# A change to a kernel

A Trainium2 kernel in raw Bass. Each change is traced through the code before it is run; then its result is given, and at the end why.

## The inputs

From the reference program:

~~~python
D_MODEL = 1024
BATCH = 1
SEQ = 256
DEPTH = 1
ROPE_THETA = 10000.0
NORM_EPS = 1e-6
Q_BLOCK = 128
MLA_HEADS = 8
MLA_NOPE_DIM = 64
MLA_ROPE_DIM = 32
MLA_QK_DIM = MLA_NOPE_DIM + MLA_ROPE_DIM
MLA_V_DIM = 64
MLA_Q_LORA = 768
MLA_KV_LORA = 256
MLA_WIDTH = MLA_HEADS * MLA_V_DIM
DIFF_HEADS = 4
DIFF_HEAD_DIM = 64
DIFF_V_DIM = 2 * DIFF_HEAD_DIM
DIFF_WIDTH = DIFF_HEADS * DIFF_V_DIM
N_BRANCHES = 2
IN_WIDTH = MLA_Q_LORA + MLA_KV_LORA + MLA_ROPE_DIM + 3 * DIFF_WIDTH + N_BRANCHES * D_MODEL
N_EXPERTS = 32
TOP_K = 4
D_EXPERT = D_MODEL
SWIGLU_ALPHA = 1.702
SWIGLU_LIMIT = 7.0
kernel_name = 'hybrid_mla_diffattn_gated_moe'
~~~

The reference program's inputs, by name, type and shape:

~~~text
x: float32 [1, 256, 1024]
attn_norm: float32 [1, 1024]
w_in: float32 [1, 1024, 4640]
mla_q_lat_norm: float32 [1, 768]
mla_kv_lat_norm: float32 [1, 256]
mla_w_uq: float32 [1, 768, 768]
mla_w_ukv: float32 [1, 256, 1024]
mla_q_norm: float32 [1, 96]
mla_k_norm: float32 [1, 96]
diff_q_norm: float32 [1, 64]
diff_k_norm: float32 [1, 64]
diff_lambda_q1: float32 [1, 64]
diff_lambda_k1: float32 [1, 64]
diff_lambda_q2: float32 [1, 64]
diff_lambda_k2: float32 [1, 64]
diff_subln: float32 [1, 128]
w_branch_mla: float32 [1, 512, 1024]
w_branch_diff: float32 [1, 512, 1024]
w_out: float32 [1, 1024, 1024]
ffn_norm: float32 [1, 1024]
w_router: float32 [1, 1024, 32]
b_router: float32 [1, 32]
w_mlp1: float32 [1, 32, 1024, 2048]
b_mlp1: float32 [1, 32, 2048]
w_mlp2: float32 [1, 32, 1024, 1024]
b_mlp2: float32 [1, 32, 1024]
~~~

## The kernel

This version passes the check below. Parts that the changes do not touch are left out, as marked.

~~~python
import math
from contextlib import ExitStack
import numpy as np
import concourse.bass as bass
from concourse import mybir
F32 = mybir.dt.float32
F32R = mybir.dt.float32r
I32 = mybir.dt.int32
ALU = mybir.AluOpType
ACT = mybir.ActivationFunctionType
AX = mybir.AxisListType
P = 128
SEQ, D = 256, 1024
NM = SEQ // P
KD = D // P
# ... lines 16 to 18 left out
Q_LORA, KV_LORA = 768, 256
KQ, KKV = Q_LORA // P, KV_LORA // P
# ... lines 21 to 24 left out
E, TOP_K, F = 32, 4, D
# ... lines 26 to 28 left out
PAIRS = E // 2
JOBS = ROUNDS * PAIRS
COLS = ROUNDS * E + 2
O_Q, O_KV = 0, Q_LORA
# ... lines 33 to 35 left out
HALF = 512
RING, SLOT = 12, 2048
HEAD_RING = 8
BUFFERS = RING - 1 - HEAD_RING
HEAD_HOMES, HI_HOMES = (0, 1, 2, 3, 6, 7, 8, 9), (4, 5, 10)
DOUBLE, QUAD = 2 * SLOT, 4 * SLOT
EXTRA = 2
WIDE = RING // 2 + EXTRA
QUADS = WIDE // 2
# ... lines 45 to 51 stand in the diff
FRONT, LAST = FRONT_PAIRS * JOB_CHUNKS, (PAIRS - FRONT_PAIRS) // 2
assert CYCLE % WIDE == 0 and max(ONCE) < FRONT - WIDE and FRONT_PAIRS + 2 * LAST + 1 == PAIRS
BIG = 1e30
QKA_ORDER = (0, 4, 1, 5, 2, 6, 3, 7)
# ... lines 56 to 70 left out
HEAD = head_chunks()
NHEAD = len(HEAD)
FREE_AT = NHEAD - 6, NHEAD - 4, NHEAD - 3, NHEAD - 2, NHEAD, NHEAD
HALF_FREE = {3: NHEAD - 5, 4: NHEAD - 4, 5: NHEAD - 3, 6: NHEAD - 1}
SPLIT = [n for n, c in enumerate(HEAD) if c[0] not in ("w_uq", "w_ukv")]
# ... lines 76 to 101 left out
HEAD_AT = [P * sum(nk * cols for _, _, nk, _, cols in HEAD[:n]) for n in range(NHEAD)]
def chunk_index(matrix, k, c0):
    return next(n for n, (w, k0, nk, c, _) in enumerate(HEAD) if (w, c) == (matrix, c0) and k0 <= k < k0 + nk)
def build(nc, x, x_turned, g_turned, q_lat_norm, kv_lat_norm, b1, b2, head_w, expert_q, rows, out):
    ctx = ExitStack()
    with ctx:
        def sb(name, cols, dt=F32, parts=P):
            return ctx.enter_context(nc.sbuf_tensor(name, [parts, cols], dt))
        sems = {}
        def sem(name):
            if name not in sems:
                sems[name] = ctx.enter_context(nc.semaphore(name))
            return sems[name]
        with nc.sbuf_tensor("ring_s", [P, RING * SLOT], F32R) as ring_s, \
             nc.sbuf_tensor("feat_s", [P, KD * SEQ], F32R) as feat_s, \
# ... lines 117 to 123 left out
        tok_r = sb("tok_r", NM * D)
# ... lines 125 to 138 left out
        v3 = lambda t, a: t.rearrange("p (a b) -> p a b", a=a)
        acc = v3(acc_r[:], NM)
        xn, xT_raw = v3(tok_r[:], NM), v3(tok_r[:], KD)
        featT = v3(feat_s[:], KD), v3(ring_s[:, (RING - 1) * SLOT:RING * SLOT], KD)
# ... lines 143 to 169 left out
        y_sb = late_r[:, DOUBLE:DOUBLE + D]
        fold = sb("fold", E)
        ident, before, ones = sb("ident", P), sb("before", P), sb("ones", P)
# ... lines 173 to 193 left out
        bank = [ctx.enter_context(nc.psum_tensor(f"bank{i}", [P, HALF], F32)) for i in range(8)]
        landed = [sem(f"landed{s}") for s in range(WIDE + len(ONCE))]
        head_landed = [sem(f"head_landed{s}") for s in range(HEAD_RING)]
        ring_used = sem("ring_used")
        extra = [pool_r[:, 0:DOUBLE], pool_r[:, DOUBLE:2 * DOUBLE]]
        once = [gate_r[:], qkT_r[:], late_r[:, 0:DOUBLE]]
        def head_slot(n, cols=SLOT):
            s = HEAD_HOMES[n % HEAD_RING]
            return ring[:, s * SLOT:s * SLOT + cols]
# ... lines 203 to 207 left out
        def split_views(n):
            _, _, nk, _, cols = HEAD[n]
            lo = HEAD_HOMES[n % HEAD_RING] * SLOT
            lo = ring_s[:, lo:lo + nk * cols]
            if n == NHEAD - 2:
                return tok_s[:, 0:nk * cols], lo
            hi = HI_HOMES[(n if n < NHEAD - 2 else n - 2) % BUFFERS] * SLOT
            return ring_s[:, hi:hi + nk * cols], lo
# ... lines 216 to 218 left out
        def load_expert_chunk(eng, n, c, pair):
            half = slice(c % 2 * DOUBLE, (c % 2 + 1) * DOUBLE)
            eng.dma_start(slot(n), expert_q[pair, c // 2, :, half]).then_inc(landed[slot_of(n)], 16)
# ... lines 222 to 225 left out
        tab_v = tab.rearrange("p (m c) -> p m c", m=NM)
        rope_d = qkT_r[:, 3 * D:3 * D + HALF].rearrange("p (m h j c) -> p m h j c", m=NM, h=2, j=4)
        rope_a = qkT_r[:, 3 * D + HALF:3 * D + HALF + HALF // 2].rearrange("p (m h j c) -> p m h j c", m=NM, h=2, j=4)
        nope_gain = qkT_r[:, 3 * D + HALF + HALF // 2:3 * D + HALF + HALF // 2 + NOPE]
# ... lines 230 to 246 stand in the diff
                if n == 6:
                    sp.dma_start(g_qlat, gain(q_lat_norm, Q_LORA)).then_inc(sem("lat_gain_landed"), 16)
                    sp.dma_start(g_kvlat, gain(kv_lat_norm, KV_LORA)).then_inc(sem("lat_gain_landed"), 16)
                if n == 7:
# ... lines 251 to 257 stand in the diff
                part = slice(c % 2 * DOUBLE + a * SLOT, c % 2 * DOUBLE + (a + 1) * SLOT)
                sp.dma_start(slot(n)[:, a * SLOT:(a + 1) * SLOT], expert_q[pair, c // 2, :, part])\
                  .then_inc(landed[slot_of(n)], 16)
            firsts = [n for n in range(NHEAD, NHEAD + FRONT) if n - NHEAD not in ONCE]
            firsts.insert(0, firsts.pop(WIDE - 1))
            for n in firsts:
                place, s_ = ring_place(n), slot_of(n)
                if place >= WIDE:
                    before_n = next(i for i in range(NHEAD, n) if i - NHEAD not in ONCE and ring_place(i) == place - WIDE)
                    if n in HALVED:
                        sp.wait_ge(sem("half_used"), place - WIDE + 1)
                        load_half(n, 0)
                    sp.wait_ge(ring_used, before_n + 1)
                elif s_ == 0:
                    sp.wait_ge(sem("valued"), HD + HA)
                elif s_ == 1:
                    sp.wait_ge(sem("qka_turned"), HA)
                    sp.wait_ge(sem("o_turned"), 4)
                else:
                    if n in HALVED:
                        sp.wait_ge(ring_used, HALF_FREE[s_])
                        load_half(n, 0)
                    sp.wait_ge(ring_used, FREE_AT[s_ - EXTRA])
# ... lines 281 to 284 left out
            def load_pair(i, pair, cycle):
                for c in range(0, JOB_CHUNKS, 2):
                    at = (i * JOB_CHUNKS + c) // 2
                    sp.wait_ge(ring_used, CYCLE * cycle + NHEAD + FRONT + 2 * at + 1 - WIDE + 1)
                    sp.dma_start(quad(at), expert_q[pair, c // 2]).then_inc(landed[quad_slot(at)], 16)
# ... lines 290 to 294 left out
            for c in range(PIECES[0][0]):
                sp.wait_ge(ring_used, NHEAD + FRONT + CYCLE * LAST + c - WIDE + 1)
                half = slice(c % 2 * DOUBLE, (c % 2 + 1) * DOUBLE)
                sp.dma_start(end_home(c), expert_q[PAIRS - 1, c // 2, :, half]).then_inc(landed[end_slot(c)], 16)
            for q, (c, k, nk) in enumerate(PIECES):
                if k == 0:
                    sp.wait_ge(ring_used, NHEAD + FRONT + CYCLE * LAST + c - WIDE + 1)
# ... lines 302 to 304 left out
            sp.wait_ge(sem("counted"), 1)
            most = sp.value_load(fullest_i[0:1, 0:1], min_val=0, max_val=SEQ)
            for i in range(2 * NM):
                m, c = i % 2, slice((i // 2) * HALF, (i // 2 + 1) * HALF)
                sp.wait_ge(sem("acc_added"), 4 * (PAIRS - 1) + i + 1)
                sp.dma_start(out[m * P:(m + 1) * P, c], acc[:, m, c]).then_inc(sem("stored"), 16)
            sp.wait_ge(sem("stored"), 16 * 2 * NM)
            with sp.If(most > SLOTS):
                for c in range(PIECES[0][0], JOB_CHUNKS, 2):
                    sp.sem_inc(landed[end_slot(c)], 16)
                with sp.Fori(1, ROUNDS) as r:
                    with sp.If(most > r * SLOTS):
                        with sp.Fori(0, PAIRS // 2) as j:
                            load_pair(1, 2 * j, r * (PAIRS // 2) + j - (FRONT_PAIRS + 1) // 2)
                            load_pair(0, 2 * j + 1, r * (PAIRS // 2) + j - FRONT_PAIRS // 2)
                        sp.wait_ge(sem("rounds_added"), r)
                        for m in range(NM):
                            sp.dma_start(out[m * P:(m + 1) * P, :], acc[:, m]).then_inc(sem("stored"), 16)
                        sp.wait_ge(sem("stored"), 16 * 2 * NM + 16 * NM * r)
# ... lines 324 to 332 stand in the diff
            pool.memset(weight[:], 0.0).then_inc(sem("const_set"), 1)
            pool.memset(fold[:], 0.0).then_inc(sem("const_set"), 1)
            pool.wait_ge(sem("const_set"), 8)
            pool.affine_select(out=ident[:], in_=ident[:], compare_op=ALU.not_equal, fill=1.0, base=0,
                               pattern=[[-1, P]], channel_multiplier=1).then_inc(sem("ident_ready"), 1)
# ... lines 338 to 342 left out
            for q in range(4):
                pool.affine_select(out=fold[:], in_=fold[:], compare_op=ALU.not_equal, fill=1.0, base=-E * q,
                                   pattern=[[-1, E]], channel_multiplier=1).then_inc(sem("const_set"), 1)
                pool.wait_ge(sem("const_set"), 9 + q)
# ... lines 347 to 378 left out
            for m in range(NM):
# ... lines 380 to 383 left out
                pool.tensor_tensor(t4[:, :, NOPE:NOPE + quarter], a, b, ALU.subtract).then_inc(sem("qka_scaled"), 1)
                pool.tensor_tensor(t4[:, :, NOPE + quarter:], c, d, ALU.add).then_inc(sem("qka_scaled"), 1)
# ... lines 386 to 409 left out
        def _(pe):
            def turn(dst, src, rows=P):
                return pe.transpose(dst, src, ident[0:rows, 0:rows])
            def split_part(banks, n, ks, ms=range(NM)):
                name, k0, nk, _, cols = HEAD[n]
# ... lines 415 to 421 stand in the diff
                        for left, right in ((0, hi), (0, lo), (1, hi)):
                            mm = pe.matmul(banks[m][:, 0:cols], featT[left][:, first + k, m * P:(m + 1) * P], right[:, k - k0, :],
                                           start=(k == 0 and left == 0 and right is hi),
                                           stop=(k == kmax - 1 and left == 1), skip_group_check=True)
                if ks[-1] == k0 + nk - 1 and ms[-1] == NM - 1:
                    mm.then_inc(ring_used, 1)
                elif ks[-1] == kmax - 1 and (name, HEAD[n][3]) == ("w_out", HALF):
                    mm.then_inc(sem("h_first"), 1)
# ... lines 430 to 438 stand in the diff
                return bank[2 * (u % 4)], bank[2 * (u % 4) + 1]
# ... lines 440 to 449 stand in the diff
                b = unit(4 + m)
                pe.wait_ge(sem("lat_ready"), 2 * (m + 1))
                for k in range(KQ + KKV):
                    src = qlat[:, m, k * P:(k + 1) * P] if k < KQ else kvlat[:, m, (k - KQ) * P:(k - KQ + 1) * P]
                    mm = turn(b[k // 4][:, (k % 4) * P:(k % 4 + 1) * P], src)
# ... lines 455 to 460 left out
            def up_part(b, n, k, first, m, c, at, ends):
                hi, lo = (v3(v, HEAD[n][2]) for v in split_views(n))
                for left, right in ((0, hi), (0, lo), (1, hi)):
                    mm = pe.matmul(b, latT[left][:, k, m * P:(m + 1) * P], right[:, at, c],
                                   start=(first and left == 0 and right is hi), stop=(ends and left == 1),
                                   skip_group_check=True)
                return mm
            for i, n in enumerate(UP[:-1]):
# ... lines 469 to 473 left out
                mm.then_inc(ring_used, 1)
# ... lines 475 to 480 left out
            mm.then_inc(ring_used, 1)
# ... lines 482 to 488 left out
            def diff_scores(i):
                if i:
                    pe.wait_ge(sem("scored"), 2 * i)
                for m in range(NM):
                    for a in range(2):
                        half = slice(a * DD, (a + 1) * DD)
                        mm = pe.matmul(bank[a][:, m * P:(2 * m + 1) * P], dqkT[half, i, m * P:(m + 1) * P],
                                       dqkT[half, SUB // 2 + i, 0:(m + 1) * P], start=(m == 0), stop=True,
                                       skip_group_check=True)
                        if m == NM - 1:
                            mm.then_inc(sem("scores"), 1)
            def scores(s):
                pe.wait_ge(sem("scored"), s - 1)
                for m in range(NM):
                    q = qkaT[0:QK_A, s - SUB, m * P:(m + 1) * P]
                    k = qkaT[0:QK_A, HA + s - SUB, 0:(m + 1) * P]
                    mm = pe.matmul(bank[s % 2][:, m * P:(2 * m + 1) * P], q, k, start=(m == 0), stop=True,
                                   skip_group_check=True)
# ... lines 507 to 652 left out
            def logits(m):
                pe.wait_ge(sem("partial_copied"), m + 1)
                pe.matmul(bank[5][:, m * E:(m + 1) * E], partial[:, m * P:(m + 1) * P], fold[:],
                          start=True, stop=True, skip_group_check=True).then_inc(sem("logits"), 1)
# ... lines 657 to 665 left out
            def start_u(f, j, start=True):
                pe.wait_ge(sem("pick_ready"), j + 1)
                for g in range(2):
                    q = slice((2 * g + f) * E, (2 * g + f + 1) * E)
                    pe.matmul(bank[2 * f + g][:], pick[q].rearrange("p e s -> p (e s)"), b1_sb[q, :],
                              start=start, stop=False, skip_group_check=True)
            split_part((bank[2], bank[3]), n + 2, range(KD // 2), (0,))
            split_part((bank[2], bank[3]), n + 3, range(KD // 2, KD - 2), (0,))
            split_part((bank[2], bank[3]), n + 3, range(KD - 2, KD), (0,))
# ... lines 675 to 681 stand in the diff
                    for left, right in ((0, hi), (0, lo), (1, hi)):
                        mm = pe.matmul(bank[1 if a else 3][:, 0:HALF // 2], featT[left][:, k, P:], right[:, k - HEAD[chunk][1], cols],
                                       start=(k == 0 and left == 0 and right is hi), stop=(k == KD - 1 and left == 1),
                                       skip_group_check=True)
# ... lines 686 to 688 left out
            mm.then_inc(ring_used, 1)
# ... lines 690 to 695 left out
            part_logits(1, slice(0, P)).then_inc(sem("partials"), 1)
# ... lines 697 to 701 left out
            last_quarter(n + 3, range(KD - 2, KD), 1).then_inc(ring_used, 1)
# ... lines 703 to 714 left out
            part_logits(1, slice(P, SEQ)).then_inc(sem("partials"), 1)
# ... lines 716 to 727 left out
            def count_tokens():
                for m in range(NM):
                    mm = pe.matmul(bank[3][:, 0:E], ones[:], chosen_v[:, m], start=(m == 0), stop=(m == 1),
                                   skip_group_check=True)
# ... lines 732 to 745 left out
            def pair_arrive(i, cycle, c, end=False):
# ... lines 747 to 754 left out
                elif c % 2 == 0:
                    laps = JOB_CHUNKS // QUADS
                    pe.wait_ge(landed[quad_slot(at)], 16 * laps * cycle + 16 * quad_lap(at))
                return quad(at)[:, c % 2 * DOUBLE:(c % 2 + 1) * DOUBLE]
            def turn_act(half):
# ... lines 760 to 770 stand in the diff
                            pe.matmul(bank[2 * h + m][:, a * HALF // 2:(a + 1) * HALF // 2], weightT[e, m * P:(m + 1) * P],
                                      part[e, :], start=(a == 0), stop=False, skip_group_check=True)
                    pe.matmul(bank[2 * h + m][:], gatedT[:, m * P:(m + 1) * P], y_sb[:, h * HALF:(h + 1) * HALF],
                              start=not second, stop=True, skip_group_check=True).then_inc(sem("scattered"), 1)
            def pair(i, cycle, first=False, second=False, ahead=True, end=False):
                j = i if cycle is None else FRONT_PAIRS + 2 * cycle + i
                begun = [(c, k) for c, k, _ in PIECES]
                if not ahead and not end:
# ... lines 779 to 781 left out
                    pe.wait_ge(sem("acc_added"), 4 * j - 2)
                    start_u(0, j)
                for f in range(2):
                    if f == 1:
                        if not first:
                            pe.wait_ge(sem("acc_added"), 4 * j)
                            start_u(1, j)
                    for k in range(KD):
                        if first and f == 0:
                            if k in (1, 4):
                                first_gather(1, range(4, 6) if k == 1 else range(6, KD))
                            if k in (0, 2, 6):
                                pe.wait_ge(sem("xT_copied"), (0, 2, 6).index(k) + 1)
# ... lines 795 to 800 left out
                        for g, b in enumerate((bank[2 * f], bank[2 * f + 1])):
                            for e in range(2):
                                mm = pe.matmul(b[e * SLOTS:(e + 1) * SLOTS, :], xT[:, k, e * SLOTS:(e + 1) * SLOTS],
                                               w[:, e, g, :], start=(late and k == 0), stop=(k == KD - 1),
                                               skip_group_check=True)
                        if k % 2:
                            mm.then_inc(ring_used, 1)
# ... lines 808 to 815 left out
                for c in range(4):
# ... lines 817 to 821 left out
                    for q in range(4):
                        k = 4 * (c % 2) + q
                        if end and (8 + c, q) in begun:
                            pe.wait_ge(sem(f"piece_landed{begun.index((8 + c, q))}"), 16)
# ... lines 826 to 829 left out
                        if c == 2 and q == (1 if end else 3):
                            if q == 3:
                                mm.then_inc(ring_used, 1)
                            pe.wait_ge(sem("gatedT_copied"), j + 1)
                            if ahead:
# ... lines 835 to 841 stand in the diff
                        pe.wait_ge(sem("act_ready1"), j + 1)
                        turn_act(1)
                        pe.wait_ge(sem("gated_ready"), j + 1)
                        for m in range(NM):
                            mm = turn(bank[2][:, m * P:(m + 1) * P], gated[:, m].rearrange("p e s -> p (e s)"))
# ... lines 847 to 851 left out
                        if ahead:
                            pe.wait_ge(sem("onehot_ready"), j + 2)
                            gather(0)
                if ahead:
                    pe.wait_ge(sem("acc_added"), 4 * j + 2)
# ... lines 857 to 862 stand in the diff
                pair(i, None, second=(i == FRONT_PAIRS - 1))
            with pe.Fori(0, LAST) as j:
                pair(0, j)
                pair(1, j)
            pair(0, LAST, ahead=False, end=True)
# ... lines 868 to 875 left out
        def _(act):
            act.dma_start(g_col[:], g_turned).then_inc(sem("gain_landed"), 16)
            def x_hi(k):
                act.activation(featT[0][:, k], xT_raw[:, k], ACT.Copy, scale=g_col[:, k:k + 1]).then_inc(sem("x_hi"), 1)
# ... lines 880 to 883 left out
            def chunk_hi(n, halves=1):
                if n:
                    act.wait_ge(head_landed[n % HEAD_RING], 16 * (n // HEAD_RING + 1))
                if n == NHEAD - 2:
                    act.wait_ge(sem("merged_turned"), 2 * NM)
                elif n >= BUFFERS:
                    act.wait_ge(ring_used, (n if n < NHEAD - 2 else n - 2 + BUFFERS) - BUFFERS + 1)
                _, _, nk, _, cols = HEAD[n]
                for a in range(halves):
                    c = slice(a * nk * cols // halves, (a + 1) * nk * cols // halves)
                    ins = act.copy(split_views(n)[0][:, c], head_slot(n, nk * cols)[:, c])
                    if a == halves - 1:
                        ins.then_inc(sem("hi_ready"), 1)
                    else:
                        ins.then_inc(sem("first_hi"), 1)
            def split_hi(i, halves=1):
                chunk_hi(SPLIT[i], halves)
            act.wait_ge(sem("const_set"), 8)
# ... lines 902 to 919 stand in the diff
            split_hi(4)
            act.wait_ge(sem("x_squared"), NM)
            act.activation(ssq[:, 0:NM], ssq[:, 0:NM], ACT.Sqrt, bias=eps[:], scale=1.0 / D).then_inc(sem("x_norm_steps"), 1)
            act.wait_ge(sem("x_norm_steps"), 2)
# ... lines 924 to 926 left out
            for u, c0 in enumerate((O_Q, O_Q + Q_LORA // 2, O_KV)):
                if u:
                    split_hi(2 * u + 3)
                act.wait_ge(ring_used, chunk_index("w_in", 4, c0) + 1)
# ... lines 931 to 944 left out
            act.activation(ssq[:, 4:6], ssq[:, 4:6], ACT.Sqrt, bias=eps[:], scale=1.0 / Q_LORA).then_inc(sem("lat_rooted"), 1)
# ... lines 946 to 956 left out
            act.wait_ge(ring_used, chunk_index("w_in", 4, O_DQ) + 1)
# ... lines 958 to 970 left out
            act.wait_ge(ring_used, chunk_index("w_in", 4, O_DK) + 1)
# ... lines 972 to 979 left out
            act.wait_ge(ring_used, chunk_index("w_uq", 4, 0) + 1)
# ... lines 981 to 986 left out
            act.wait_ge(ring_used, chunk_index("w_ukv", 0, 0) + 1)
            for i in range(2):
                for m in range(NM):
                    b = bank[2 * ((9 + i) % 4) + m][:].rearrange("p (h d) -> p h d", h=4)
                    act.copy(qka[:, m, HA + 4 * i:HA + 4 * i + 4, 0:NOPE], b[:, :, 0:NOPE]).then_inc(sem("k_copied"), 1)
                    act.copy(va[:, m, 4 * i:4 * i + 4, :], b[:, :, NOPE:]).then_inc(sem("unit_copied"), 1)
# ... lines 993 to 1013 left out
            def oT_copy(i):
                act.wait_ge(sem("o_turned"), i + 1)
                act.wait_ge(ring_used, chunk_index("w_bd", 0, 0) - (1 if i < 2 else 0))
                k = 4 * (i // 2)
                act.copy(featT[0][:, k:k + 4, (i % 2) * P:(i % 2 + 1) * P], v3(bank[i][:], 4)).then_inc(sem("featT_hi"), 1)
# ... lines 1019 to 1059 left out
            for p_ in range(0, HA, 2):
                i = QKA_ORDER[p_]
                act.wait_ge(sem("qka_turned"), p_ + 1)
                act.copy(qkaT[0:QK_A, 2 * i:2 * i + 2, :], v3(bank[p_][0:QK_A, :], 2)).then_inc(sem("qkaT_copied0"), 1)
# ... lines 1064 to 1066 left out
            for s in range(SUB, HEADS + 1):
# ... lines 1068 to 1074 left out
                if s == HEADS:
                    probsT_copy(t - 1)
                    act.wait_ge(ring_used, chunk_index("w_bd", 0, 0))
# ... lines 1078 to 1119 left out
            def tT_copy(i):
                h, m = i // 2, i % 2
                act.wait_ge(sem("t_turned"), i + 1)
                if i == 1:
                    act.wait_ge(ring_used, chunk_index("w_out", 0, HALF) + 1)
                act.copy(tT[:, 4 * h:4 * h + 4, m * P:(m + 1) * P], v3(bank[4 + i][:], 4)).then_inc(sem("tT_copied"), 1)
            def last_tT_copy(a):
# ... lines 1127 to 1129 left out
                else:
                    act.wait_ge(ring_used, chunk_index("w_out", 4, HALF) + 1)
                act.copy(tT[:, 4 + 2 * a:6 + 2 * a, P:], v3(bank[7 - a][:, 0:HALF // 2], 2)).then_inc(sem("tT_copied"), 1)
# ... lines 1133 to 1143 left out
            def h_root(m):
                act.wait_ge(sem("h_squared"), 3 + 2 * m)
                act.wait_ge(sem("h_biased"), 1 + m)
                act.activation(ssq[:, 54 + m:55 + m], ssq[:, 52 + m:53 + m], ACT.Sqrt, bias=ssq[:, 56 + m:57 + m],
                               scale=1.0 / D).then_inc(sem("h_rooted"), 1)
            def t_scale(m):
# ... lines 1150 to 1152 left out
                act.activation(t_sb[:, m], acc[:, m], ACT.Copy, scale=rstd[:, 54 + m:55 + m]).then_inc(sem("t_scaled"), 1)
# ... lines 1154 to 1163 left out
            last_tT_copy(1)
            last_square(1)
            h_root(1)
            t_scale(1)
# ... lines 1168 to 1174 stand in the diff
                    act.wait_ge(sem(f"act_turned{f}"), j + 1)
                    act.wait_ge(ring_used, JOB_CHUNKS * j + NHEAD)
                    act.copy(aT[f], v3(bank[6 + f][:], 4)).then_inc(sem(f"aT_copied{f}"), 1)
                act.wait_ge(sem("gated_turned"), j + 1)
                if not first:
                    act.wait_ge(sem("scattered"), 4 * j)
                if second:
                    act.wait_ge(sem("weightT_steps"), 1)
                act.copy(gatedT, bank[2][:, 0:SEQ]).then_inc(sem("gatedT_copied"), 1)
                if second:
# ... lines 1185 to 1196 stand in the diff
                with act.Fori(1, ROUNDS) as r:
                    with act.If(most > r * SLOTS):
                        with act.Fori(0, PAIRS) as p_:
                            pair(r * PAIRS + p_)
        @block.vector
        def _(dve):
# ... lines 1203 to 1206 left out
                dve.wait_ge(sem("dve_chain"), chain[0])
            tt, ts, stt = dve.tensor_tensor, dve.tensor_scalar, dve.scalar_tensor_tensor
            dve.memset(logit_v[:, :, E:], -SENTINEL).then_inc(sem("sentinels"), 1)
            def split_lo(i, halves=(0, 1)):
# ... lines 1211 to 1220 stand in the diff
            def turned_lo(i, k, m, b, before):
                dve.wait_ge(sem("featT_hi"), before + i + 1)
                c = slice(m * P, (m + 1) * P)
                tt(featT[1][:, k:k + 4, c], v3(bank[b][:], 4), featT[0][:, k:k + 4, c], ALU.subtract)\
                    .then_inc(sem("featT_ready"), 1)
            def x_lo(k):
# ... lines 1227 to 1241 stand in the diff
                split_lo(i)
            dve.wait_ge(sem("small_landed"), 16)
            link(tt(scratch_m[:, 0:2 * DD], lam_in[:, 0:2 * DD], lam_in[:, 2 * DD:], ALU.mult))
            dve.tensor_reduce(lam[:, 0:2], v3(scratch_m[:, 0:2 * DD], 2), AX.X, ALU.add).then_inc(sem("lambda_steps"), 1)
# ... lines 1246 to 1249 left out
                stt(qlat[:, m], qlat[:, m], rstd[:, 4 + m:5 + m], g_qlat, ALU.mult, ALU.mult).then_inc(sem("lat_ready"), 1)
                stt(kvlat[:, m, 0:KV_LORA], kvlat[:, m, 0:KV_LORA], rstd[:, 6 + m:7 + m], g_kvlat, ALU.mult, ALU.mult)\
                    .then_inc(sem("lat_ready"), 1)
            def up_lo(i):
# ... lines 1254 to 1260 stand in the diff
                c = slice(m * P, (m + 1) * P)
                tt(latT[1][:, 4 * i:4 * i + 4, c], v3(bank[2 * m + i][:], 4), latT[0][:, 4 * i:4 * i + 4, c],
                   ALU.subtract).then_inc(sem("latT_ready"), 1)
            def qkd_sum(h, m):
# ... lines 1265 to 1268 left out
            def qkd_rotate(h, m):
# ... lines 1270 to 1282 left out
                tt(x1, a, b, ALU.subtract).then_inc(sem("qkd_ready"), 1)
                tt(x2, c, d, ALU.add).then_inc(sem("qkd_ready"), 1)
# ... lines 1285 to 1307 left out
            def scale_mask(s):
# ... lines 1309 to 1313 left out
                stt(scored[:, s % 4], bank[s % 2][:, 0:3 * P], scale, mask, ALU.mult, ALU.add).then_inc(sem("scored"), 1)
# ... lines 1315 to 1319 left out
            def combine(i):
# ... lines 1321 to 1326 left out
                for m in range(NM):
                    c = slice(0, P) if m == 0 else slice(P, 3 * P)
                    stt(one[:, c], two[:, c], by[:, m:m + 1], one[:, c], ALU.mult, ALU.add).then_inc(sem("combined"), 1)
# ... lines 1330 to 1402 left out
            def gate(name, h, g0, b0):
                dve.wait_ge(ring_used, chunk_index(name, 0, h * HALF) + 1)
                for m in range(NM):
                    g = gates[:, m, g0 + h * HALF:g0 + (h + 1) * HALF]
                    tt(g, bank[b0 + m][:], g, ALU.mult).then_inc(sem("branch_gated"), 1)
# ... lines 1408 to 1429 left out
            def h_add(h, m):
                c = slice(h * HALF, (h + 1) * HALF)
                tt(acc[:, m, c], bank[2 * h + m][:], acc[:, m, c], ALU.add).then_inc(sem("h_ready"), 1)
            dve.wait_ge(ring_used, chunk_index("w_out", 4, 0) + 1)
# ... lines 1434 to 1438 left out
            ts(ssq[:, 56:58], ssq[:, 50:52], 1.0 / D, EPS, ALU.mult, ALU.add).then_inc(sem("h_biased"), 1)
# ... lines 1440 to 1449 left out
            def choose(m):
# ... lines 1451 to 1453 left out
                stt(logit_v[:, m, 0:E], bank[5][:, m * E:(m + 1) * E], rstd[:, 54 + m:55 + m], b_rt,
                    ALU.mult, ALU.add).then_inc(sem("logits_read"), 1)
# ... lines 1456 to 1480 left out
            for a in range(2):
# ... lines 1482 to 1484 left out
                else:
                    dve.wait_ge(ring_used, chunk_index("w_out", 4, HALF) + 1)
                tt(acc[:, 1, c], bank[1 if a else 3][:, 0:HALF // 2], acc[:, 1, c], ALU.add).then_inc(sem("h_ready"), 1)
            dve.wait_ge(sem("h_squared"), 4)
            stt(ssq[:, 57:58], ssq[:, 60:61], 1.0 / D, ssq[:, 57:58], ALU.mult, ALU.add).then_inc(sem("h_biased"), 1)
# ... lines 1490 to 1504 left out
                ts(weight_v[:, m, 0:E], expd_v[:, m], grec[:, m:m + 1], None, ALU.mult).then_inc(sem("weights_ready"), 1)
            def onehots(j):
                for m in range(NM):
                    ins = tt(onehot[:, m], iota_b, spread(place_v[:, m, bass.ds(2 * j, 2)]), ALU.is_equal)
# ... lines 1509 to 1515 stand in the diff
                if first:
                    dve.wait_ge(sem("weights_ready"), NM)
                else:
                    dve.wait_ge(sem("gated_turned"), j)
                for m in range(NM):
                    ins = tt(gated[:, m], onehot[:, m], spread(weight_v[:, m, bass.ds(2 * j, 2)]), ALU.mult)
                ins.then_inc(sem("gated_ready"), 1)
                dve.wait_ge(sem("gathered"), 2 * j + 3)
                dve.wait_ge(sem("gated_ready"), j + 1)
                onehots(j + 1).then_inc(sem("onehot_ready"), 1)
                for f in range(2):
                    dve.wait_ge(ring_used, JOB_CHUNKS * j + NHEAD + KD // 2 * (f + 1))
                    if f == 1:
                        dve.wait_ge(sem("act_turned0"), j + 1)
                    elif not first:
                        dve.wait_ge(sem("act_turned1"), j)
                    ts(glu, bank[2 * f][:], LIMIT, None, ALU.min).then_inc(sem(f"glu_ready{f}"), 1)
                    ts(lin, bank[2 * f + 1][:], LIMIT, -LIMIT, ALU.min, ALU.max).then_inc(sem(f"lin_ready{f}"), 1)
                    dve.wait_ge(sem(f"glu_ready{f}"), j + 1)
                    dve.wait_ge(sem(f"lin_ready{f}"), 2 * j + 1)
                    stt(lin, lin, 1.0, glu, ALU.add, ALU.mult).then_inc(sem(f"lin_ready{f}"), 1)
                    dve.wait_ge(sem(f"lin_ready{f}"), 2 * j + 2)
                    dve.wait_ge(sem(f"sig_ready{f}"), j + 1)
                    tt(act_out, lin, sig, ALU.mult).then_inc(sem(f"act_ready{f}"), 1)
                picks(j + 1).then_inc(sem("pick_ready"), 1)
                if first:
                    dve.wait_ge(sem("counts"), 1)
                    link(dve.tensor_reduce(fullest[:, 0:1], bank[3][:, 0:E], AX.X, ALU.max))
# ... lines 1544 to 1557 stand in the diff
                for r in range(1, ROUNDS):
                    ts(place_v[:, m, r * E:(r + 1) * E], place_v[:, m, 0:E], -float(SLOTS * r), None, ALU.add)\
                        .then_inc(sem("placed"), 1)
                    dve.tensor_copy(weight_v[:, m, r * E:(r + 1) * E], weight_v[:, m, 0:E]).then_inc(sem("placed"), 1)
# ... lines 1562 to 1568 stand in the diff
                with dve.Fori(1, ROUNDS) as r:
                    with dve.If(most > r * SLOTS):
                        dve.wait_ge(sem("stored"), 16 * 2 * NM + 16 * NM * (r - 1))
                        dve.sem_inc(sem("round_steps"), 1)
                        with dve.Fori(0, PAIRS) as p_:
                            pair(r * PAIRS + p_, ahead=False, again=True)
                        dve.wait_ge(sem("acc_added"), 4 * PAIRS * (r + 1))
# ... lines 1576 to 1578 left out
def rope_tables():
    cols = []
# ... lines 1581 to 1588 left out
    for name, k0, nk, c0, cols in HEAD:
# ... lines 1590 to 1596 left out
    both = np.concatenate([up, down], axis=1)
# ... lines 1598 to 1626 left out
~~~

## The check

Each version is built for the chip and then run in the instruction-level simulator with its race detector on. The run must end, and the outputs must be finite and agree with the reference within bounds. A version can fail by a data race, a semaphore race, a deadlock, NaN or inf, wrong values, a read of memory that it has not written, or a refusal by the build. The simulator fills memory that was never written with NaN and refuses most reads of bytes that still belong to an earlier tile. The race detector takes semaphore waits and drains, with what follows from them, as order. Queue order serves between TensorE's matmuls and transposes, except in the row-tile case below; on another engine it does not order a compute instruction's write after an earlier compute instruction's read, whatever the distance. It also counts as data races, when nothing orders them, two engines on one PSUM bank and 32-partition quadrant, reads included; two matmuls from different row tiles of one tiling mode into one bank and quadrant; and two Pool instructions in which different Q7 cores both read or both write the same 16 partitions, the cores being counted from each operand's start partition. A wait on an engine's compute instruction covers its earlier compute instructions. Most reads of SBUF or PSUM bytes last written under another tensor's name are refused, padding included.

## Change 1, to the kernel above

~~~diff
--- before.py
+++ after.py
@@ -45,7 +45,7 @@
 ONCE = (33, 42, 51)
 FRONT_PAIRS = 5
 PIECES = tuple((c, k, 2) for c in range(8, 11) for k in (0, 2)) + ((11, 0, 2), (11, 2, 1), (11, 3, 1))
-WARM = 30
+WARM = 11
 FIRST_PARTS, FIRST_BANKS = (range(2), range(2, 6), range(6, KD)), (6, 7, 5)
 JOB_CHUNKS = 3 * KD // 2
 CYCLE = 2 * JOB_CHUNKS
@@ -230,17 +230,18 @@
         block = ctx.enter_context(nc.Block())
         @block.sync
         def _(sp):
-            HALF_K = KD // 2 * SEQ
             for n, (_, _, nk, _, cols) in enumerate(HEAD):
-                if n == 0:
-                    src = head_w[0:P * nk * cols].rearrange("(p n) -> p n", p=P)
+                src = head_w[HEAD_AT[n]:HEAD_AT[n] + P * nk * cols].rearrange("(p n) -> p n", p=P)
+                if n < 2:
                     for q in range(2):
-                        c = slice(q * HALF_K // 2, (q + 1) * HALF_K // 2)
-                        sp.dma_start(tok_r[:, c], x_turned[:, c]).then_inc(sem(f"xT_landed{q}"), 16)
-                        c = slice(q * nk * cols // 2, (q + 1) * nk * cols // 2)
-                        sp.dma_start(head_slot(0, nk * cols)[:, c], src[:, c])\
-                          .then_inc(head_landed[0] if q else sem("first_landed"), 16)
-                    sp.dma_start(tok_r[:, HALF_K:], x_turned[:, HALF_K:]).then_inc(sem("xT_landed2"), 16)
+                        c = slice(q * 2 * SEQ, (q + 1) * 2 * SEQ)
+                        if n == 0:
+                            sp.dma_start(tok_r[:, c], x_turned[:, c]).then_inc(sem(f"xT_landed{q}"), 16)
+                        c = slice(q * 2 * cols, (q + 1) * 2 * cols)
+                        sp.dma_start(head_slot(n, nk * cols)[:, c], src[:, c])\
+                          .then_inc(head_landed[n] if q else sem(f"first_landed{n}"), 16)
+                    if n == 0:
+                        sp.dma_start(tok_r[:, 4 * SEQ:], x_turned[:, 4 * SEQ:]).then_inc(sem("xT_landed2"), 16)
                     continue
                 if 4 <= n < 4 + NM:
                     sp.dma_start(acc[:, n - 4], x[(n - 4) * P:(n - 3) * P, :]).then_inc(sem(f"x_landed{n - 4}"), 16)
@@ -251,7 +252,6 @@
                     sp.dma_start(rows_sb[:], rows).then_inc(sem("small_landed"), 16)
                 if n >= HEAD_RING:
                     sp.wait_ge(ring_used, n - HEAD_RING + 1)
-                src = head_w[HEAD_AT[n]:HEAD_AT[n] + P * nk * cols].rearrange("(p n) -> p n", p=P)
                 sp.dma_start(head_slot(n, nk * cols), src).then_inc(head_landed[n % HEAD_RING], 16)
             def load_half(n, a):
                 pair, c = (n - NHEAD) // JOB_CHUNKS, (n - NHEAD) % JOB_CHUNKS
@@ -324,9 +324,9 @@
                         sp.sem_inc(sem("round_steps"), 1)
         @block.gpsimd
         def _(pool):
+            pool.memset(ones[:], 1.0).then_inc(sem("const_set"), 1)
             pool.memset(ident[:], 0.0).then_inc(sem("const_set"), 1)
             pool.memset(before[:], 1.0).then_inc(sem("const_set"), 1)
-            pool.memset(ones[:], 1.0).then_inc(sem("const_set"), 1)
             pool.memset(mask, 0.0).then_inc(sem("const_set"), 1)
             pool.memset(eye[:], 0.0).then_inc(sem("const_set"), 1)
             pool.memset(eps[:], EPS).then_inc(sem("const_set"), 1)
@@ -415,7 +415,7 @@
                 i = SPLIT.index(n)
                 first = 4 if name == "w_ba" else 0
                 kmax = KD if name in ("w_in", "w_out") else 4
-                pe.wait_ge(sem("lo_ready"), 2 * i + (2 if ks[-1] >= k0 + nk // 2 else 1))
+                pe.wait_ge(sem("lo_ready"), 2 * i - (0 if ks[-1] >= k0 + nk // 2 else 1))
                 hi, lo = (v3(v, nk) for v in split_views(n))
                 for m in ms:
                     for k in ks:
@@ -430,9 +430,9 @@
             def split_product(banks, chunks):
                 for n in chunks:
                     split_part(banks, n, range(HEAD[n][1], HEAD[n][1] + HEAD[n][2]))
-            pe.wait_ge(sem("ident_ready"), 1)
+            pe.wait_ge(sem("const_set"), 1)
             for i in range(WARM):
-                turn(bank[7][:, 0:P], ident[:])
+                pe.matmul(bank[7][:, 0:P], ones[:], ones[:], start=True, stop=True, skip_group_check=True)
             def unit(u):
                 if u >= 4:
                     pe.wait_ge(sem("unit_copied"), 2 * (u - 3))
@@ -440,10 +440,31 @@
             def project(u, c0):
                 i = chunk_index("w_in", 0, c0)
                 split_product(unit(u), (i, i + 1))
-            for k in range(KD):
-                pe.wait_ge(sem("x_lo"), k + 1)
-                split_part(unit(0), 2 * k // KD, (k,))
-            project(1, O_Q + Q_LORA // 2)
+            def first_part(n, ks, hi_sem, hi_count, lo_sem, lo_count):
+                banks, cols = unit(0), HEAD[n][4]
+                hi, lo = (v3(v, HEAD[n][2]) for v in split_views(n))
+                pe.wait_ge(sem("x_hi"), ks[-1] + 1)
+                pe.wait_ge(sem(hi_sem), hi_count)
+                for left, right in ((0, hi), (1, hi), (0, lo)):
+                    if left == 1:
+                        pe.wait_ge(sem("x_lo"), ks[-1] + 1)
+                    elif right is lo:
+                        pe.wait_ge(sem(lo_sem), lo_count)
+                    for k in ks:
+                        for m in range(NM):
+                            mm = pe.matmul(banks[m][:, 0:cols], featT[left][:, k, m * P:(m + 1) * P],
+                                           right[:, k - HEAD[n][1], :], start=(k == 0 and left == 0 and right is hi),
+                                           stop=(k == KD - 1 and right is lo), skip_group_check=True)
+                return mm
+            for k in range(KD // 2):
+                mm = first_part(0, (k,), "first_hi", k + 1, "first_split", k + 1)
+            mm.then_inc(ring_used, 1)
+            first_part(1, (4, 5), "first_hi", KD // 2 + 1, "lo_ready", 1)
+            first_part(1, (6, 7), "hi_ready", 1, "lo_ready", 2).then_inc(ring_used, 1)
+            pe.wait_ge(sem("ident_ready"), 1)
+            for k in range(0, KD // 2, 2):
+                split_part(unit(1), 2, (k, k + 1))
+            split_product(unit(1), (3,))
             project(2, O_KV)
             project(3, O_DQ)
             for m in range(NM):
@@ -675,7 +696,7 @@
             h_turn(0, 0)
             h_turn(0, 1)
             def last_quarter(chunk, ks, a):
-                pe.wait_ge(sem("lo_ready"), 2 * SPLIT.index(chunk) + 2)
+                pe.wait_ge(sem("lo_ready"), 2 * SPLIT.index(chunk))
                 hi, lo = (v3(v, HEAD[chunk][2]) for v in split_views(chunk))
                 cols = slice(a * HALF // 2, (a + 1) * HALF // 2)
                 for k in ks:
@@ -760,11 +781,11 @@
                 for c in range(4):
                     mm = turn(bank[6 + half][:, c * P:(c + 1) * P], act_out[:, c * P:(c + 1) * P])
                 mm.then_inc(sem(f"act_turned{half}"), 1)
-            def scatter(h, j, second):
+            def scatter(h, j, second, ms=range(NM)):
                 pe.wait_ge(sem(f"y_copied{h}"), j + 1)
                 if second:
                     pe.wait_ge(sem("b2_landed"), 32)
-                for m in range(NM):
+                for m in ms:
                     if second:
                         e = slice(h * E, (h + 1) * E)
                         for a, part in enumerate(b2_sb):
@@ -835,7 +856,7 @@
                                 pe.wait_ge(sem("xT_copied"), 2 * j + 5)
                             if second:
                                 pe.wait_ge(sem("weightT_steps"), 2)
-                            scatter(0, j, second)
+                            scatter(0, j, second, (0,) if end else range(NM))
                     if c != 2 or end:
                         mm.then_inc(ring_used, 1)
                     if c == 0:
@@ -857,6 +878,9 @@
                     start_u(0, j + 1)
                 if first:
                     pe.wait_ge(sem("counted"), 1)
+                if end:
+                    scatter(0, j, second, (1,))
+                    pe.wait_ge(sem("y_end"), 1)
                 scatter(1, j, second)
             pair(0, None, first=True)
             for i in range(1, FRONT_PAIRS):
@@ -902,18 +926,30 @@
             act.activation(ssq[:, 63:64], eps[:], ACT.Copy)
             act.wait_ge(sem("gain_landed"), 16)
             hi, raw = split_views(0)[0], head_slot(0, HEAD[0][2] * HEAD[0][4])
+            def first_hi(k):
+                c = slice(k * HEAD[0][4], (k + 1) * HEAD[0][4])
+                act.copy(hi[:, c], raw[:, c]).then_inc(sem("first_hi"), 1)
+            def second_hi(q):
+                c = slice(q * 2 * HEAD[1][4], (q + 1) * 2 * HEAD[1][4])
+                act.copy(split_views(1)[0][:, c], head_slot(1, HEAD[1][2] * HEAD[1][4])[:, c])\
+                   .then_inc(sem("hi_ready" if q else "first_hi"), 1)
             for q in range(2):
                 act.wait_ge(sem(f"xT_landed{q}"), 16)
                 x_hi(2 * q)
                 x_hi(2 * q + 1)
-                act.wait_ge(head_landed[0] if q else sem("first_landed"), 16)
-                c = slice(q * HEAD[0][4] * 2, (q + 1) * HEAD[0][4] * 2)
-                act.copy(hi[:, c], raw[:, c]).then_inc(sem("hi_ready" if q else "first_hi"), 1)
+                act.wait_ge(head_landed[0] if q else sem("first_landed0"), 16)
+                first_hi(2 * q)
+                first_hi(2 * q + 1)
             act.wait_ge(sem("xT_landed2"), 16)
-            for k in range(KD // 2, KD):
-                x_hi(k)
-            split_hi(1, 2)
-            split_hi(2)
+            x_hi(4)
+            x_hi(5)
+            act.wait_ge(sem("first_landed1"), 16)
+            second_hi(0)
+            x_hi(6)
+            x_hi(7)
+            act.wait_ge(head_landed[1], 16)
+            second_hi(1)
+            split_hi(2, 2)
             split_hi(3)
             x_square(0)
             x_square(1)
@@ -1168,7 +1204,7 @@
             for m in range(NM):
                 act.wait_ge(sem("top_negated"), m + 1)
                 act.activation(expd_v[:, m], logit_v[:, m, 0:E], ACT.Exp, bias=negtop[:, m:m + 1]).then_inc(sem("router_exped"), 1)
-            def pair(j, first=False, second=False):
+            def pair(j, first=False, second=False, end=False):
                 for f in range(2):
                     act.wait_ge(sem(f"glu_ready{f}"), j + 1)
                     act.activation(sig, glu, ACT.Sigmoid, scale=ALPHA).then_inc(sem(f"sig_ready{f}"), 1)
@@ -1185,12 +1221,16 @@
                     act.copy(weightT[:], bank[2][0:2 * E, SEQ:]).then_inc(sem("weightT_steps"), 1)
                 act.wait_ge(ring_used, JOB_CHUNKS * j + NHEAD + 10)
                 act.copy(y_sb[:, 0:HALF], bank[4][:]).then_inc(sem("y_copied0"), 1)
+                if end:
+                    act.wait_ge(ring_used, JOB_CHUNKS * j + NHEAD + JOB_CHUNKS)
+                    act.copy(y_sb[:, HALF:HALF + HALF // 2], bank[5][:, 0:HALF // 2]).then_inc(sem("y_end"), 1)
             pair(0, first=True)
             with act.Fori(1, FRONT_PAIRS - 1) as j:
                 pair(j)
             pair(FRONT_PAIRS - 1, second=True)
-            with act.Fori(FRONT_PAIRS, PAIRS) as j:
+            with act.Fori(FRONT_PAIRS, PAIRS - 1) as j:
                 pair(j)
+            pair(PAIRS - 1, end=True)
             act.wait_ge(sem("counted"), 1)
             most = act.value_load(fullest_i[0:1, 0:1], min_val=0, max_val=SEQ)
             with act.If(most > SLOTS):
@@ -1211,10 +1251,10 @@
                 n = SPLIT[i]
                 _, _, nk, _, cols = HEAD[n]
                 hi, lo = split_views(n)
-                if i in (0, 1, 27) and halves == (0,):
-                    dve.wait_ge(sem("first_hi"), (0, 1, 27).index(i) + 1)
+                if i in (1, 2, 27) and halves == (0,):
+                    dve.wait_ge(sem("first_hi"), (1, 2, 27).index(i) + KD // 2 + 1)
                 else:
-                    dve.wait_ge(sem("hi_ready"), n + 1)
+                    dve.wait_ge(sem("hi_ready"), n)
                 for a in halves:
                     c = slice(a * nk * cols // 2, (a + 1) * nk * cols // 2)
                     tt(lo[:, c], head_slot(n, nk * cols)[:, c], hi[:, c], ALU.subtract).then_inc(sem("lo_ready"), 1)
@@ -1227,15 +1267,23 @@
                 dve.wait_ge(sem("x_hi"), k + 1)
                 stt(featT[1][:, k], xT_raw[:, k], g_col[:, k:k + 1], featT[0][:, k], ALU.mult, ALU.subtract)\
                     .then_inc(sem("x_lo"), 1)
+            def first_lo(k):
+                hi, lo = split_views(0)
+                c = slice(k * HEAD[0][4], (k + 1) * HEAD[0][4])
+                dve.wait_ge(sem("first_hi"), k + 1)
+                tt(lo[:, c], head_slot(0, HEAD[0][2] * HEAD[0][4])[:, c], hi[:, c], ALU.subtract).then_inc(sem("first_split"), 1)
             for q in range(2):
                 x_lo(2 * q)
                 x_lo(2 * q + 1)
-                split_lo(0, (q,))
-            for k in range(KD // 2, KD):
-                x_lo(k)
-            split_lo(1, (0,))
-            split_lo(1, (1,))
-            for i in range(2, 9):
+                first_lo(2 * q)
+                first_lo(2 * q + 1)
+            for q in range(2):
+                x_lo(KD // 2 + 2 * q)
+                x_lo(KD // 2 + 2 * q + 1)
+                split_lo(1, (q,))
+            split_lo(2, (0,))
+            split_lo(2, (1,))
+            for i in range(3, 9):
                 if i == 5:
                     dve.wait_ge(sem("x_norm_steps"), 1)
                     dve.reciprocal(rstd[:, 0:NM], ssq[:, 0:NM]).then_inc(sem("x_norm_steps"), 1)
@@ -1254,7 +1302,7 @@
                 n = UP[i]
                 _, _, nk, _, cols = HEAD[n]
                 hi, lo = split_views(n)
-                dve.wait_ge(sem("hi_ready"), n + 1)
+                dve.wait_ge(sem("hi_ready"), n)
                 tt(lo, head_slot(n, nk * cols), hi, ALU.subtract).then_inc(sem("up_ready"), 1)
             def latT_lo(m, i):
                 dve.wait_ge(sem("unit_copied"), 9 + 2 * m + i)
@@ -1509,7 +1557,7 @@
                 return ins
             def picks(j):
                 return dve.tensor_copy(pick, spread(eye[:, bass.ds(2 * j, 2)]))
-            def pair(j, first=False, ahead=True, again=False):
+            def pair(j, first=False, ahead=True, again=False, end=False):
                 if again:
                     xT_copy(j, 6)
                 dve.wait_ge(sem("onehot_ready"), j + 1)
@@ -1544,14 +1592,15 @@
                     dve.tensor_copy(fullest_i[:], fullest[:, 0:1]).then_inc(sem("counted"), 1)
                 if ahead:
                     xT_copy(j + 1, 0)
-                for h in range(2):
-                    if h == 1:
+                for i in range(2 * NM):
+                    h, m = i // NM, i % NM
+                    if i == (1 if end else 2):
+                        c = slice(HALF + HALF // 2 if end else HALF, D)
                         dve.wait_ge(ring_used, JOB_CHUNKS * j + NHEAD + JOB_CHUNKS)
-                        dve.tensor_copy(y_sb[:, HALF:], bank[5][:]).then_inc(sem("y_copied1"), 1)
-                    for m in range(NM):
-                        dve.wait_ge(sem("scattered"), 4 * j + 2 * h + m + 1)
-                        a = acc[:, m, h * HALF:(h + 1) * HALF]
-                        tt(a, bank[2 * h + m][:], a, ALU.add).then_inc(sem("acc_added"), 1)
+                        dve.tensor_copy(y_sb[:, c], bank[5][:, c.start - HALF:]).then_inc(sem("y_copied1"), 1)
+                    dve.wait_ge(sem("scattered"), 4 * j + i + 1)
+                    a = acc[:, m, h * HALF:(h + 1) * HALF]
+                    tt(a, bank[i][:], a, ALU.add).then_inc(sem("acc_added"), 1)
             pair(0, first=True)
             dve.memset(place_v[:, :, ROUNDS * E:], 0.0).then_inc(sem("placed"), 1)
             for m in range(NM):
@@ -1562,7 +1611,7 @@
             dve.wait_ge(sem("placed"), NM + 2 * NM * (ROUNDS - 1) + 1)
             with dve.Fori(1, PAIRS - 1) as j:
                 pair(j)
-            pair(PAIRS - 1, ahead=False)
+            pair(PAIRS - 1, ahead=False, end=True)
             dve.wait_ge(sem("acc_added"), 4 * PAIRS)
             most = dve.value_load(fullest_i[0:1, 0:1], min_val=0, max_val=SEQ)
             with dve.If(most > SLOTS):
~~~

### Trace

1. Hunks in order.
- `WARM` goes from 30 to 11.
- SP loads chunks 0 and 1 in halves on `first_landed0/1` and `head_landed[0/1]`; `src` is hoisted.
- Pool sets `ones` first, on `const_set`.
- `split_part` and `last_quarter` wait for smaller `lo_ready` counts.
- The warm-up becomes matmuls of `ones` into bank 7.
- `first_part` replaces the first products, into banks 0 and 1, with `x_hi`, `x_lo`, `first_hi`, `first_split`, `lo_ready`, `hi_ready`.
- `scatter` gains `ms`; the end pair splits scatter 0 and waits for `y_end`.
- ACT gains `first_hi`/`second_hi`, a reordered start, and an `end` copy from bank 5.
- DVE gains `first_lo`, new `hi_ready` counts, and a reordered tail that copies half of bank 5.

2. SP loads. For n=0 the x columns are 0:512, 512:1024 and 1024 on, as `HALF_K` (4*256 = 1024) gave. Chunk halves are `q*2*cols`, with nk=4 as the k ranges 0..3 and 4..7 show. `head_landed[1]` gets 16 from the second half of chunk 1 and 16 more from chunk 9, so `16 * (n // HEAD_RING + 1)` = 32 still holds for n=9. The first half has its own semaphore, so neither wait can be met by the other DMA.

3. Warm-up. Who writes `ones` before PE reads it? `pool.memset(ones[:], 1.0)` is now the first increment, and PE waits for `const_set` 1. `ident` is read later; `pe.wait_ge(sem("ident_ready"), 1)` still stands before `project` and the turns. The operands are fp32 SBUF and the output is PSUM, which is legal. Bank 7's later users begin on PE too, so nothing of the warm-up is left half ordered.

4. ACT and DVE start. ACT order: x_hi 0,1; first_hi 1,2; x_hi 2,3; first_hi 3,4; x_hi 4,5; `second_hi(0)` makes `first_hi` 5; x_hi 6,7; `second_hi(1)` makes `hi_ready` 1; `split_hi(2, 2)` makes `first_hi` 6 and `hi_ready` 2. DVE's `first_lo(k)` waits for `first_hi` k+1; `split_lo(1,(0,))` waits for 0+4+1 = 5; `split_lo(1,(1,))` takes the else branch and waits for `hi_ready` 1; `split_lo(2,(0,))` waits for 6. Split 27 waits for 7, one after chunk 2's. DVE's reads of the raw slot follow ACT's DMA waits through these semaphores. These counts agree.

5. `lo_ready`. Chunk 0 now counts on `first_split`, so split index i ends at 2i: chunk 1 gives 1 and 2, chunk 2 gives 3 and 4. PE waits 1 and 2 for chunk 1, then `2*2-1` = 3 at ks (0,1) and 4 at (2,3); `last_quarter` waits for `2 * SPLIT.index(chunk)`. `hi_ready` starts at chunk 1, so chunk n ends at n, matching `split_lo` and `up_lo`. Any further waits in left-out lines cannot be checked.

6. `first_part`. At k=0 each of banks 0 and 1 gets `start` only with left 0, right hi; the later terms accumulate. `stop` falls at k=7, right lo, which is the last term. For (4,5) it waits for `x_hi` 6, `first_hi` 5, `x_lo` 6, `lo_ready` 1; for (6,7) 8, `hi_ready` 1, 8, `lo_ready` 2. `ring_used` rises once after chunk 0, once after chunk 1, and `split_part` raises it at k=3 of chunk 2: the old order. Could it deadlock? DVE's x_lo 4,5 and ACT's x_hi need nothing from PE before `split_hi(3)`, whose hi home is chunk 0's and which waits for `ring_used` 1. PE gives that after chunk 0, with no need of chunk 3.

7. End pair, PE. `scatter(0, j, second, (0,))` raises `scattered` to 4j+1; after the last down product, `scatter(0, j, second, (1,))` gives 4j+2; `scatter(1)` gives 4j+3 and 4j+4. DVE's `4 * j + i + 1` matches. For i=0..3 the bank is `2*h+m` = i. With j=15 DVE adds bank 0, copies from bank 5, then waits for 62 before adding bank 1. PE's second scatter needs only `y_copied0`, so no cycle arises.

8. End pair, `y_sb` columns. ACT writes 512:768 and DVE 768:1024 (`slice(HALF + HALF // 2 ...)`). PE reads 512:1024 only after `y_end` 1 and `y_copied1` j+1. The bytes are disjoint and both halves are awaited.

9. End pair, PSUM. What orders the two reads of bank 5? ACT: `act.wait_ge(ring_used, JOB_CHUNKS * j + NHEAD + JOB_CHUNKS)`, then `act.copy(..., bank[5][:, 0:HALF // 2])`. DVE: `dve.wait_ge(ring_used, JOB_CHUNKS * j + NHEAD + JOB_CHUNKS)`, then `dve.tensor_copy(y_sb[:, c], bank[5][:, c.start - HALF:])`, columns 256:512. Both are released by the same `ring_used` increment and both cover all 128 partitions. DVE's earlier wait, `scattered` 4j+1, follows ACT's `y_copied0` copy of bank 4, but not ACT's later copy of bank 5. ACT waits on nothing that DVE raises after its copy, and DVE waits on nothing of `y_end` before its own. PE waits for both, which orders only what comes afterwards.

10. Do the disjoint columns help? The Trainium skill's PSUM page says two different engines on one bank and quadrant collide even at disjoint columns, ScalarE reads against VectorE reads included. The check counts reads too. So the pair is an unordered bank conflict in all four quadrants of bank 5. Formerly DVE alone copied bank 5 here.

11. Remaining: ACT's loop now stops at `PAIRS - 1` and `pair(PAIRS - 1, end=True)` takes the last j, so `glu_ready` and `y_copied0` counts continue unbroken. The extra rounds use `end=False` on both engines, and `y_end` is needed only once.

12. The start-up recount holds on the printed lines. The fault is the split copy out of bank 5 in the last pair: it is on the path of every run and no semaphore orders the two engines. The forecast is a data race by PSUM bank conflict between ACT and DVE.

Verdict before the run: it fails with a data race (chance of passing: 6 in 100).

### Result

The version failed with a data race.

~~~text
PsumBankConflict: PSUM bank conflict (core 0): Activation READ(bank5) and the earlier DVE READ(bank5) both use PSUM bank 5, partitions 0-31, and nothing orders them: the earlier instruction is DVE instruction #606 and engine Activation is only synchronized with DVE instructions through #603.
Prior Instruction I-4916 : DVE TensorCopy wait:S[ring_used]>=224 out=[dt.float32@late_r_set+4864:[[5632, 128], [1, 256]]] in=[dt.float32@bank5_set+256:[[512, 128], [1, 256]]]  update:S[y_copied1]++1
Current Instruction I-4134 : ACT TensorCopy wait:S[ring_used]>=224 out=[dt.float32@late_r_set+4608:[[5632, 128], [1, 256]]] in=[dt.float32@bank5_set:[[512, 128], [1, 256]]]  update:S[y_end]++1
~~~

## Trying a fix

Steps 9 and 10 found this fault: DVE instruction #606 and the ACT copy both read bank5 after ring_used>=224, while ACT is synchronized with DVE only through #603. A repair can order the copies; a DVE wait for y_end does so and keeps the split.

~~~diff
--- before.py
+++ after.py
@@ -1598,4 +1598,6 @@
                         c = slice(HALF + HALF // 2 if end else HALF, D)
                         dve.wait_ge(ring_used, JOB_CHUNKS * j + NHEAD + JOB_CHUNKS)
+                        if end:
+                            dve.wait_ge(sem("y_end"), 1)
                         dve.tensor_copy(y_sb[:, c], bank[5][:, c.start - HALF:]).then_inc(sem("y_copied1"), 1)
                     dve.wait_ge(sem("scattered"), 4 * j + i + 1)
~~~

ACT raises y_end on completing its bank 5 read, so the DVE read now follows it. No cycle arises: the ACT copy needs ring_used 224, which PE gives before its own y_end wait, and nothing DVE does after its copy. The semaphore rises once and the wait is emitted only in the end pair, so no count shifts. What remains is a fault later in the tail or extra rounds that this one hid. Chance of passing: 88 in 100.

The patched version passed the check.

The run confirms that the pair on bank 5 is ordered and that no other fault shows, though the patched version was not run on a chip. The patch cures the fault. It gives up the overlap of the two half copies; the split itself stays. PE's own wait for `y_end` is now implied by `y_copied1`. ACT waiting for `y_copied1` before its copy would be another place to mend. Ordering the two copies is not the only repair: DVE alone copying bank 5, as before the change, would also remove the conflict, but would give up the split.

## Why change 1 failed

The rule is the check's, and the Trainium skill's PSUM page agrees: two engines on one bank and quadrant collide, reads against reads and disjoint columns included. Before the change DVE alone copied bank 5, and ACT's copy was of bank 4. On a chip the two copies can overlap, since both wait for the same `ring_used` value, and for such an overlap the page measures `PSUM_COLLISION` and wrong data for ScalarE read with VectorE read. Not run on a chip.

The trace in hindsight. The forecast was right for the right cause, and steps 9 and 10 decided it. Recounts agree: 32 for chunk 9's `head_landed[1]`, `first_hi` 5, 6 and 7, `lo_ready` 3 and 4 for chunk 2, `scattered` 62 at j=15. Step 5 left waits in omitted lines open. The patched version keeps the start-up counts, the split scatter and both half copies of bank 5, and the check found no fault in them or in the omitted `lo_ready` waits on the schedule run.

To carry over. When a PSUM evacuation is split between ScalarE and VectorE, check whether both halves lie in one bank and quadrant; two reads that nothing orders, such as two released by one semaphore value, can collide there even at disjoint columns.
